# A change to a kernel

A Trainium2 kernel in raw Bass. Each change is traced through the code before it is run; then its result is given, and at the end why.

## The inputs

From the reference program:

~~~python
D_MODEL = 1024
BATCH = 1
SEQ = 256
DEPTH = 4
N_MIXERS = 3
N_META = 16
BLOCK_Q = 128
RMS_EPS = 1e-6
SB_HEADS = 8
SB_HEAD_DIM = D_MODEL // SB_HEADS
SB_SCALE = 1.0 / math.sqrt(SB_HEAD_DIM)
MLA_HEADS = 8
MLA_NOPE_DIM = 128
MLA_ROPE_DIM = 64
MLA_V_DIM = 128
MLA_Q_RANK = 3 * D_MODEL // 8
MLA_KV_RANK = D_MODEL // 4
MLA_SCALE = 1.0 / math.sqrt(MLA_NOPE_DIM + MLA_ROPE_DIM)
ROPE_THETA = 10000.0
RW_HEAD_DIM = 64
RW_HEADS = D_MODEL // RW_HEAD_DIM
RW_DECAY_LORA = 64
RW_A_LORA = 64
RW_GATE_LORA = 160
RW_LN_EPS = 64e-5
D_FF = ((8 * D_MODEL // 3 + 127) // 128) * 128
N_SB = (DEPTH + 2) // 3
N_MLA = (DEPTH + 1) // 3
N_RWKV = DEPTH // 3
kernel_name = 'hybrid_sb_mla_rwkv7_macaron'
_drawn_inputs = setup_inputs
def setup_inputs(seed: int = 0) -> dict:
    key = jax.random.key(seed)
    counter = [0]
    def nxt():
        counter[0] += 1
        return jax.random.fold_in(key, counter[0])
    def nrm(shape, scale):
        return jax.random.normal(nxt(), shape, jnp.float32) * scale
    def gain(shape):
        return 1.0 + nrm(shape, 0.05)
    d = D_MODEL
    mla_in_w = MLA_Q_RANK + MLA_KV_RANK + MLA_ROPE_DIM
    return {
        'x': nrm((BATCH, SEQ, d), 1.0),
        'meta_tokens': nrm((N_META, d), 1.0),
        'norm_gains': gain((DEPTH, 3, 2, d)),
        'ffn_w_in': nrm((DEPTH, 2, d, 2 * D_FF), d ** -0.5),
        'ffn_w_out': nrm((DEPTH, 2, D_FF, d), D_FF ** -0.5),
        'sb_w_in': nrm((N_SB, d, 3 * SB_HEADS * SB_HEAD_DIM), d ** -0.5),
        'sb_w_out': nrm((N_SB, SB_HEADS * SB_HEAD_DIM, d), (SB_HEADS * SB_HEAD_DIM) ** -0.5),
        'mla_w_in': nrm((N_MLA, d, mla_in_w), d ** -0.5),
        'mla_q_norm': gain((N_MLA, MLA_Q_RANK)),
        'mla_kv_norm': gain((N_MLA, MLA_KV_RANK)),
        'mla_w_uq': nrm((N_MLA, MLA_Q_RANK, MLA_HEADS * (MLA_NOPE_DIM + MLA_ROPE_DIM)), MLA_Q_RANK ** -0.5),
        'mla_w_ukv': nrm((N_MLA, MLA_KV_RANK, MLA_HEADS * (MLA_NOPE_DIM + MLA_V_DIM)), MLA_KV_RANK ** -0.5),
        'mla_w_out': nrm((N_MLA, MLA_HEADS * MLA_V_DIM, d), (MLA_HEADS * MLA_V_DIM) ** -0.5),
        'rw_mix': jax.random.uniform(nxt(), (N_RWKV, 6, d), jnp.float32),
        'rw_w_in': nrm((N_RWKV, 3, d, d), d ** -0.5),
        'rw_w0': jax.random.uniform(nxt(), (N_RWKV, d), jnp.float32, -6.0, -1.0),
        'rw_w1': nrm((N_RWKV, d, RW_DECAY_LORA), d ** -0.5),
        'rw_w2': nrm((N_RWKV, RW_DECAY_LORA, d), 0.3 * RW_DECAY_LORA ** -0.5),
        'rw_a0': nrm((N_RWKV, d), 0.1),
        'rw_a1': nrm((N_RWKV, d, RW_A_LORA), d ** -0.5),
        'rw_a2': nrm((N_RWKV, RW_A_LORA, d), 0.3 * RW_A_LORA ** -0.5),
        'rw_g1': nrm((N_RWKV, d, RW_GATE_LORA), d ** -0.5),
        'rw_g2': nrm((N_RWKV, RW_GATE_LORA, d), RW_GATE_LORA ** -0.5),
        'rw_k_k': 0.85 + nrm((N_RWKV, d), 0.05),
        'rw_k_a': gain((N_RWKV, d)),
        'rw_r_k': nrm((N_RWKV, RW_HEADS, RW_HEAD_DIM), 0.1),
        'rw_ln_w': gain((N_RWKV, d)),
        'rw_ln_b': nrm((N_RWKV, d), 0.01),
        'rw_w_out': nrm((N_RWKV, d, d), d ** -0.5),
    }
def setup_inputs(seed=0):
    import zlib
    import numpy as np
    out = dict(_drawn_inputs(seed))
    spreads = {}
    factors = {'rw_w1': 4.462, 'rw_w2': 4.647, 'rw_a0': 2.753, 'rw_ln_b': 8.0}
    for name, (base, spread) in spreads.items():
        noise = np.random.default_rng([zlib.crc32(name.encode()), seed]).standard_normal(out[name].shape)
        drawn = base * np.exp(spread * noise) if base else spread * noise
        out[name] = __import__('jax').numpy.asarray(drawn.astype(out[name].dtype))
    for name, factor in factors.items():
        out[name] = (out[name] * factor).astype(out[name].dtype)
    return out
~~~

## The kernel

This version passes the check below. Parts that the changes do not touch are left out, as marked.

~~~python
from contextlib import ExitStack
import numpy as np
import concourse.bass as bass
from concourse import mybir
from concourse.alu_op_type import AluOpType as ALU
ACT = mybir.ActivationFunctionType
AX = mybir.AxisListType
F32, F32R, BF16 = mybir.dt.float32, mybir.dt.float32r, mybir.dt.bfloat16
P = 128
D = 1024
DT_ = D // P
META, SEQ = 16, 256
L = META + SEQ
DEPTH = 4
# ... lines 15 to 18 left out
RING = 4
# ... lines 20 to 29 left out
LP = 288
# ... lines 31 to 38 left out
        self.name, self.start, self.units, self.blocks, self.array, self.first = name, start, units, blocks, array, first
        self.iters = units // RING
        self.name_key = (name, start)
def sections(plan):
    out, at, seen = [], 0, {}
# ... lines 44 to 65 left out
        self.eng, self.sem, self.n = eng, sem, 0
# ... lines 67 to 70 left out
def build(nc, A, out, layers):
    secs = sections(plan_of(layers))
    ctx = ExitStack()
    with ctx:
        sb = lambda name, shape, dt=F32: ctx.enter_context(nc.sbuf_tensor(name, shape, dt))
        sem = lambda name: ctx.enter_context(nc.semaphore(name))
# ... lines 77 to 81 left out
        sq = sb("sq", [P, 2, L])
        pend, pad1 = sb("pend", [P, DT_, NCH - 1]), sb("pad1", [P, 1])
        acc, std, rstd = sb("acc", [P, L]), sb("std", [P, L]), sb("rstd", [P, L])
        xr = sb("xr", [P, L])
        gains = sb("gains", [P, DEPTH * 6 * DT_])
        NC = A["consts"].shape[1]
        consts = sb("consts", [P, NC])
        bc = lambda cols, width: cols.unsqueeze(2).broadcast_to([P, cols.shape[1], width])
        cbf = sb("cbf", [P, 4 * P + 16], BF16)
        ident, ones = consts[:, 0:P], consts[:, P:2 * P]
# ... lines 92 to 97 left out
        vecs = sb("vecs", [P, A["vecs"].shape[1]])
        bank = [ctx.enter_context(nc.psum_tensor(f"bank{b}", [P, 512], F32)) for b in range(8)]
        with ExitStack() as place:
            ps = lambda name, shape, dt=F32: place.enter_context(nc.sbuf_tensor(name, shape, dt))
            hid_hi, hid_lo = ps("hid_hi", [P, FT, L], F32R), ps("hid_lo", [P, FT, L], F32R)
            gs, up, sg, hid = (ps(n, [P, 2, L]) for n in ("gs", "up", "sg", "hid"))
        with ExitStack() as place:
            ps = lambda name, shape, dt=F32: place.enter_context(nc.sbuf_tensor(name, shape, dt))
            qkv = ps("qkv", [P, 24, L])
            vt = ps("vt", [P, 3, D])
            zraw, zneg, zexp, zln, zsp, prob = (ps(n, [P, 2, CAUSAL]) for n in ("zraw", "zneg", "zexp", "zln", "zsp", "prob"))
        with ExitStack() as place:
            ps = lambda name, shape, dt=F32: place.enter_context(nc.sbuf_tensor(name, shape, dt))
# ... lines 111 to 121 left out
        strict_tail_bf = cbf[:, 4 * P:4 * P + 16]
        with ExitStack() as place:
            ps = lambda name, shape, dt=F32: place.enter_context(nc.sbuf_tensor(name, shape, dt))
            r_, k_, w_, a_, v_ = (ps(n, [P, DT_, LP]) for n in ("r_", "k_", "w_", "a_", "v_"))
            g_ = ps("g_", [P, DT_, L])
            rwc = ps("rwc", [P, A["rwc"].shape[1]])
            with ExitStack() as place2:
                ps = lambda name, shape, dt=F32: place2.enter_context(nc.sbuf_tensor(name, shape, dt))
                xx, lt = ps("xx", [P, DT_, L]), ps("lt", [P, 4, L])
                lr_hi, lr_lo = ps("lr_hi", [P, 4, L], F32R), ps("lr_lo", [P, 4, L], F32R)
            with ExitStack() as place2:
                ps = lambda name, shape, dt=F32: place2.enter_context(nc.sbuf_tensor(name, shape, dt))
                cs, ex, ex2, ex3 = (ps(n, [P, DT_, L]) for n in ("cs", "ex", "ex2", "ex3"))
            with ExitStack() as place2:
                ps = lambda name, shape, dt=F32: place2.enter_context(nc.sbuf_tensor(name, shape, dt))
# ... lines 137 to 140 left out
                with ExitStack() as place3:
                    ps = lambda name, shape, dt=F32: place3.enter_context(nc.sbuf_tensor(name, shape, dt))
                    am, aml, tinv, yl = (ps(n, [TC, 2, LP]) for n in ("am", "aml", "tinv", "yl"))
                    ak, rk = ps("ak", [TC, LP]), ps("rk", [TC, LP])
                with ExitStack() as place3:
                    ps = lambda name, shape, dt=F32: place3.enter_context(nc.sbuf_tensor(name, shape, dt))
                    u_, sa = ps("u_", [TC, 256]), ps("sa", [TC, 3, 256])
                    state, spre = ps("state", [P, 256]), ps("spre", [P, 256])
            with ExitStack() as place2:
                ps = lambda name, shape, dt=F32: place2.enter_context(nc.sbuf_tensor(name, shape, dt))
                yc, ysq, ystd, yrs, yn, yg = (ps(n, [P, 2, L]) for n in ("yc", "ysq", "ystd", "yrs", "yn", "yg"))
        aks, rks = (ak[:, :], yl[:, 0, :]), (rk[:, :], yl[:, 1, :])
        bones = rwc[:, 0:P]
# ... lines 154 to 160 left out
            group_items += [("tok", T, 0), ("tok", T, 1)]
        for pr in range(2):
            group_items += [(x, pr, e) for x in ("A", "Ak", "Rb", "Rk", "akv") for e in range(2)]
            group_items += [("X", pr, e) for e in range(2)]
            for lv in range(1, LEVELS):
# ... lines 166 to 172 stand in the diff
        bank_free = [sem(f"bank_free{b}") for b in range(8)]
        sg_ready, hid_made, hhi_made, hid_ready = sem("sg_ready"), sem("hid_made"), sem("hhi_made"), sem("hid_ready")
        hg_hi_ready, hsq_ready, hacc_ready, hsum_done = (sem(n) for n in ("hg_hi_ready", "hsq_ready", "hacc_ready", "hsum_done"))
        sq_ready, sq_free = sem("sq_ready"), sem("sq_free")
        sum_done, std_ready = sem("sum_done"), sem("std_ready")
        apply_ready, h_ready = sem("apply_ready"), sem("h_ready")
        xf_ready, xhi_ready, x_ready = sem("xf_ready"), sem("xhi_ready"), sem("x_ready")
        kkraw_ready, tile_done = sem("kkraw_ready"), sem("tile_done")
        cbf_ready = sem("cbf_ready")
        act_tile, dve_tile = sem("act_tile"), sem("dve_tile")
        z_ready, zraw_ready, zneg_ready, zexp_ready, zln_ready = sem("z_ready"), sem("zraw_ready"), sem("zneg_ready"), sem("zexp_ready"), sem("zln_ready")
        zsp_ready, r_ready, prob_ready = sem("zsp_ready"), sem("r_ready"), sem("prob_ready")
        o_ready, ohi_ready = sem("o_ready"), sem("ohi_ready")
        vt_done = sem("vt_done")
        rot_ready, rope_ready = sem("rot_ready"), sem("rope_ready")
        zq_ready, ntop_ready, exp_ready, p_ready, pT_done = (sem(n) for n in ("zq_ready", "ntop_ready", "exp_ready", "p_ready", "pT_done"))
        xx_ready, xm_ready, lt_ready, lhi_ready = sem("xx_ready"), sem("xm_ready"), sem("lt_ready"), sem("lhi_ready")
        rwc_loaded, kprime_ready = sem("rwc_loaded"), sem("kprime_ready")
        kksq_ready, kkmax_ready, kkroot_ready, head_sum = (sem(n) for n in ("kksq_ready", "kkmax_ready", "kkroot_ready", "head_sum"))
        cs_ready, csprev_ready, pprev_ready, pinv_ready, pinc_ready = (sem(n) for n in ("cs_ready", "csprev_ready", "pprev_ready", "pinv_ready", "pinc_ready"))
        bonus_ready, ops_ready = sem("bonus_ready"), sem("ops_ready")
        tok_done, gram_done, akv_done, y_done, z_done = (sem(n) for n in ("tok_done", "gram_done", "akv_done", "y_done", "z_done"))
        am_ready, aml_ready = sem("am_ready"), sem("aml_ready")
        u_done, u_ready, sa_done, sa_ready, s_done = (sem(n) for n in ("u_done", "u_ready", "sa_done", "sa_ready", "s_done"))
        spre_ready, state_ready, out_done = sem("spre_ready"), sem("state_ready"), sem("out_done")
        mean_done, yc_ready, ysq_ready, var_done, ystd_ready, yg_ready = (sem(n) for n in ("mean_done", "yc_ready", "ysq_ready", "var_done", "ystd_ready", "yg_ready"))
        dve_chain, act_chain, pool_chain = sem("dve_chain"), sem("act_chain"), sem("pool_chain")
        stored = sem("stored")
        block = ctx.enter_context(nc.Block())
        def rounds(eng, sec, body, ahead, peel=False):
            if peel:
                body(0, lambda s: ahead(sec, 1, s))
            if sec.iters > 1 + peel:
                with eng.Fori(1 if peel else 0, sec.iters - 1) as i:
# ... lines 207 to 212 stand in the diff
            c = ((layer * 3 + sub) * 2 + post) * DT_ + j
            return gains[:, c:c + 1]
        uses_at = {}
# ... lines 216 to 222 stand in the diff
                uses[b] += 1
            def taken(*banks):
                for b in banks:
                    pe.wait_ge(bank_free[b], uses[b] + 1)
            def product(sec, block_of, ready, only=None, each_tile=False, first=None):
                if not only:
                    uses_at[sec.name_key] = list(uses)
                firsts = {}
                for s in range(RING):
# ... lines 232 to 235 left out
                def body(i, ahead):
                    seen = {}
                    for s in range(RING):
                        pe.wait_ge(lo_ready, sec.start + RING * i + s + 1)
# ... lines 240 to 252 left out
                if only is not None:
                    base = list(uses)
                    for b, c in firsts.items():
                        uses[b] = base[b] - c * only
                    body(only, None)
                    for b, c in firsts.items():
                        uses[b] = base[b] + c
                    return
                if first:
                    first(sec)
                rounds_plain(pe, sec, body, 1 if first else 0)
                for b, c in firsts.items():
                    uses[b] += c * sec.iters
            def rounds_plain(eng, sec, body, start=0):
                if sec.iters > 1 + start:
                    with eng.Fori(start, sec.iters) as i:
                        body(i, None)
                else:
                    body(start, None)
            x_parts, hid_parts = (x_hi, x_lo), (hid_hi, hid_lo)
            def x_ready_first(count=DT_, last_slot=0):
                base = n["x"]
                n["x"] += count
# ... lines 276 to 281 stand in the diff
                base = n["x"]
                n["x"] += DT_
                for pair in ((0, 1), (2, 3)):
                    for s in pair:
                        pe.wait_ge(lo_ready, sec.start + s + 1)
                        pe.wait_ge(bank_free[s], uses[s] + 1)
                    for k in range(DT_):
                        if pair[0] == 0:
                            pe.wait_ge(x_ready, base + k + 1)
# ... lines 291 to 304 left out
            def sum_squares(count, b):
                for k in range(count):
                    pe.wait_ge(sq_ready, n["sq"] + 1)
                    nc.tensor.matmul(bank[b][:, 0:L], ones, sq[:, n["sq"] % 2, :], start=(k == 0),
                                     stop=(k == count - 1)).then_inc(sq_free, 1)
# ... lines 310 to 317 stand in the diff
                n["hid"] += FT
                product(next(take), halves, lambda s, k: pe.wait_ge(hid_ready, 2 + base + k + 1) if s < 2 else None)
                sum_output()
            def token_major(src, dst_tokens=(0, P, TAIL)):
                g = 0
                for t0 in dst_tokens:
                    for four in range(2):
                        b = 4 + g % 4
                        claim(b)
                        for q in range(4):
                            last = nc.tensor.transpose(bank[b][:, P * q:P * q + P], src(4 * four + q)[:, t0:t0 + P], ident)
                        last.then_inc(vt_done, 1)
                        g += 1
            def head_output(v, w, b):
                claim(b)
# ... lines 333 to 336 left out
                n["head"] += 1
            def stick_breaking():
                product(next(take), whole, lambda s, k: None, first=first_round)
# ... lines 340 to 342 left out
                base = n["mhead"]
                def scores(hd):
# ... lines 345 to 352 left out
                    nc.tensor.matmul(z[:, 416:432], ident_bf, strict_tail_bf, start=False, stop=True).then_inc(z_ready, 1)
                def suffix_sums(hd):
                    z, y = bank[z_banks[hd % 4]], zsp[:, hd % 2, :]
                    pe.wait_ge(zsp_ready, base + hd + 1)
# ... lines 357 to 362 left out
                pe.wait_ge(cbf_ready, 1)
# ... lines 364 to 379 left out
            def latent_attention():
# ... lines 381 to 395 left out
                base = n["x"]
# ... lines 397 to 403 left out
                product(next(take), of_query, lambda s, k: pe.wait_ge(x_ready, base + k + 1) if s == 0 else None)
# ... lines 405 to 410 left out
                product(next(take), of_key, lambda s, k: pe.wait_ge(x_ready, base + k + 1) if s == 0 else None)
# ... lines 412 to 414 left out
                pe.wait_ge(cbf_ready, 1)
# ... lines 416 to 451 left out
            def time_mixing():
                base = n["x"]
                n["x"] += 3 * DT_
                product(next(take), whole, lambda s, k: pe.wait_ge(x_ready, base + DT_ * min(s, 2) + k + 1) if s < 3 else None)
# ... lines 456 to 463 left out
                def head_sums(tiles, first_bank, banks):
                    for k in tiles:
                        b = first_bank + k % banks
                        claim(b)
                        nc.tensor.matmul(bank[b][:, 0:L], bones, ex[:, k, :], start=True, stop=True).then_inc(head_sum, 1)
                def round_then_sums(sec):
                    first_round(sec, False)
                    pe.wait_ge(rwc_loaded, 16)
                    uses_at["kk"] = list(uses)
                    pe.wait_ge(kksq_ready, 1)
                    head_sums(range(8), 4, 4)
                product(next(take), whole, lambda s, k: None, first=round_then_sums)
                product(next(take), whole, lambda s, k: None, first=lambda sec: first_round(sec, False))
                uses_at["v"] = list(uses)
                pe.wait_ge(bonus_ready, 1)
                head_sums(range(8), 0, 8)
                pe.wait_ge(ops_ready, 1)
                taken(0, 1, 2, 3)
                for grp in range(GROUPS):
                    group(grp)
# ... lines 484 to 491 stand in the diff
                    claim(2 + k % 2)
                    pe.wait_ge(ysq_ready, k + 1)
                    nc.tensor.matmul(bank[2 + k % 2][:, 0:L], bones, ysq[:, k % 2, :], start=True, stop=True).then_inc(var_done, 1)
                base = n["x"]
                n["x"] += DT_
                product(next(take), whole, lambda s, k: pe.wait_ge(x_ready, base + k + 1) if s == 0 else None)
                sum_output()
            def group(grp):
                tiles = (2 * grp, 2 * grp + 1)
                def roll(*key):
                    claim(rolling[key])
                    return bank[rolling[key]]
                for T in range(3):
                    for half, srcs in enumerate(((a_, k_), (v_,))):
                        o = roll("tok", T, half)
                        for x, src in enumerate(srcs):
                            for pp in range(2):
                                last = nc.tensor.transpose(o[0:TC, 256 * x + P * pp:256 * x + P * pp + P],
                                                           src[:, tiles[pp], TC * T:TC * T + TC], ident)
# ... lines 511 to 594 left out
                        last.then_inc(s_done, 1)
                for pp in range(2):
                    for e in range(2):
                        q = 2 * pp + e
                        for T in range(3):
                            c = slice(TC * T, TC * T + TC)
# ... lines 601 to 607 stand in the diff
                    sum_squares(DT_, 5)
                (stick_breaking, latent_attention, time_mixing)[layer % 3]()
                swiglu()
        @block.sync
        def _(sp):
            for b in range(8):
# ... lines 614 to 619 stand in the diff
                if not first:
                    sp.wait_ge(lo_ready, u - RING + 1)
                sp.dma_start(raw[:, s, 0:sec.blocks * P],
# ... lines 623 to 631 stand in the diff
                    with sp.Fori(start, sec.iters) as i:
                        for s in range(RING):
                            load(sec, i, s)
                elif sec.iters > start:
                    for s in range(RING):
                        load(sec, start, s)
                if sec.name == "lora1":
                    sp.wait_ge(unit_used, sec.start)
                    sp.dma_start(rwc[:, :], A["rwc"]).then_inc(rwc_loaded, 16)
            sp.wait_ge(h_ready, DT_ * 3 * len(layers))
            sp.dma_start(out, h[:, :, META:L]).then_inc(stored, 16)
            sp.wait_ge(stored, 16)
# ... lines 644 to 650 stand in the diff
                act.wait_ge(raw_arrived[s], 16 * (sec.start // RING + i + 1))
                if not first:
                    act.wait_ge(unit_used, u - RING + 1)
# ... lines 654 to 660 stand in the diff
                                     scale=(4.0 if doubled else 1.0) / width).then_inc(std_ready, 1)
            def norm_in(tiles, width, wait_tile, parts=True):
                for k, src in enumerate(tiles):
                    wait_tile(k)
                    square(src, n["sq"] + k, n["sq"] + k)
# ... lines 666 to 672 stand in the diff
                    return
                for k in range(k0, k0 + count):
                    n["xf"] += 1
                    act.wait_ge(xf_ready, n["xf"])
                    nc.scalar.activation(x_hi[:, k, :], m[:, k, :], ACT.Copy).then_inc(xhi_ready, 1)
# ... lines 678 to 680 left out
            def gained(layer, sub, first=False):
                for k in range(DT_):
                    if not first:
# ... lines 684 to 686 left out
                nc.scalar.activation(m[:, :, :], h[:, :, :], ACT.Square).then_inc(hsq_ready, 1)
            def input_root():
                n["hsum"] += 1
                act.wait_ge(hsum_done, n["hsum"])
                root(5, D)
# ... lines 692 to 697 stand in the diff
                per, base = (2, n["sq"]) if two else (4, n["sq"])
                def body(i, ahead):
                    for t in range(per):
                        if two:
                            ahead(2 * t)
                        last = 2 * t + 1 if two else t
                        act.wait_ge(unit_used, sec.start + RING * i + last + 1)
                        square(bank[2 * t if two else t][:, 0:L], base + t, base + per * i + t)
                        ahead(last)
                rounds(act, sec, body, split_hi)
                n["sq"] += DT_
            def swiglu():
                sec_in, sec_out = next(take), next(take)
                base, at_start = n["sg"], uses_at[sec_in.name_key]
                def body(i, ahead):
                    first = isinstance(i, int) and i == 0
                    if first:
# ... lines 715 to 718 left out
                    for f in range(2):
                        act.wait_ge(bank_free[2 * f], at_start[2 * f] + i + 2)
                        act.wait_ge(hid_ready, base + 2 * i + f + 1)
                        nc.scalar.activation(sg[:, f, :], gs[:, f, :], ACT.Silu).then_inc(sg_ready, 1)
# ... lines 723 to 730 left out
            def take_o(count):
                act.wait_ge(o_ready, n["head"] + 1)
                nc.scalar.activation(x_hi[:, n["head"] % NH, :], bank[count][:, 0:L], ACT.Copy).then_inc(ohi_ready, 1)
                n["head"] += 1
            def take_values(dst):
                for g in range(0, 6, 2):
                    act.wait_ge(vt_done, n["vt"] + g + 1)
                    nc.scalar.activation(dst[:, g // 2, 0:512], bank[4 + g % 4][:, :], ACT.Copy).then_inc(bank_free[4 + g % 4], 1)
                n["vt"] += 6
            def stick_breaking():
# ... lines 741 to 750 left out
                base = n["mhead"]
                def softplus_parts(hd):
                    z = hd % 2
                    act.wait_ge(zneg_ready, base + hd + 1)
                    nc.scalar.activation(zexp[:, z, :], zneg[:, z, :], ACT.Exp).then_inc(zexp_ready, 1)
                    act.wait_ge(zexp_ready, base + hd + 1)
                    if hd >= 2:
                        act.wait_ge(zsp_ready, base + hd - 1)
                    nc.scalar.activation(zln[:, z, :], zexp[:, z, :], ACT.Ln, bias=one_col).then_inc(zln_ready, 1)
                softplus_parts(0)
                for hd in range(NH + 1):
                    if hd + 1 < NH:
                        softplus_parts(hd + 1)
                    if hd < NH:
                        act.wait_ge(r_ready, base + hd + 1)
                        if hd >= 2:
                            act.wait_ge(o_ready, n["head"])
# ... lines 768 to 829 left out
            def time_mixing():
# ... lines 831 to 852 left out
                def body(i, ahead):
                    for s in range(2):
                        for j in range(DT_):
                            act.wait_ge(tile_done, DT_ * s + j + 1)
                            nc.scalar.activation((w_, a_)[s][:, j, 0:L], bank[j % 4][:, 0:L], ACT.Sigmoid,
                                                 bias=vecs[:, V_W0 + DT_ * s + j:V_W0 + DT_ * s + j + 1]).then_inc(bank_free[j % 4], 1)
# ... lines 859 to 880 left out
                for sec, dst, following_mix in ((sec_k, k_, r_), (sec_r, r_, v_), (sec_v, v_, None)):
                    if sec is sec_k:
                        nc.scalar.preload_act_table(ACT.Exp)
                    def body(i, ahead):
                        for s in range(RING):
                            if i == 1 and s == 3 and following_mix is not None:
                                parts_of_mix(following_mix, sec.start + sec.units)
                            act.wait_ge(unit_used, sec.start + RING * i + s + 1)
                            nc.scalar.activation(dst[:, RING * i + s, 0:L], bank[s][:, 0:L], ACT.Copy).then_inc(bank_free[s], 1)
# ... lines 890 to 893 left out
                for grp in range(GROUPS):
# ... lines 895 to 913 left out
                    for pp in range(2):
                        act.wait_ge(out_done, 2 * grp + pp + 1)
                        nc.scalar.activation(v_[:, 2 * grp + pp, 0:L], bank[pp][:, 0:L], ACT.Copy).then_inc(bank_free[pp], 1)
                nc.scalar.preload_act_table(ACT.Sqrt)
                def head_deviation(k):
                    act.wait_ge(yc_ready, k + 1)
                    nc.scalar.activation(ysq[:, k % 2, :], yc[:, k % 2, :], ACT.Square).then_inc(ysq_ready, 1)
                    act.wait_ge(var_done, k + 1)
                    nc.scalar.activation(ystd[:, k % 2, :], bank[2 + k % 2][:, 0:L], ACT.Sqrt, bias=ln_eps_col).then_inc(ystd_ready, 1)
                head_deviation(0)
                for k in range(DT_):
                    if k + 1 < DT_:
                        head_deviation(k + 1)
                    act.wait_ge(yg_ready, k + 1)
# ... lines 928 to 938 stand in the diff
                    residual_norm_in()
                else:
                    gained(layer, 1)
                (stick_breaking, latent_attention, time_mixing)[layer % 3]()
                gained(layer, 2)
                swiglu()
        @block.gpsimd
        def _(pool):
            n = dict(apply=0, xhi=0)
            take = iter(secs)
            def split_lo(sec, i, s, first=False):
                u = sec.start + RING * i + s
                pool.wait_ge(hi_ready, u + 1)
                w = slice(0, sec.blocks * P)
                nc.gpsimd.tensor_tensor(w_lo[:, s, w], raw[:, s, w], w_hi[:, s, w], ALU.subtract).then_inc(lo_ready, 1)
            def split_section():
                def body(i, ahead):
                    for s in range(RING):
# ... lines 957 to 963 left out
            def low_parts(count, k0=0):
                for k in range(k0, k0 + count):
                    n["xhi"] += 1
                    pool.wait_ge(xhi_ready, n["xhi"])
                    nc.gpsimd.tensor_tensor(x_lo[:, k, :], m[:, k, :], x_hi[:, k, :], ALU.subtract).then_inc(x_ready, 1)
            def low_parts_of(src, ring=DT_):
                for k in range(DT_):
                    n["xhi"] += 1
                    pool.wait_ge(xhi_ready, n["xhi"])
                    nc.gpsimd.tensor_tensor(x_lo[:, k, :], src[:, k % ring, 0:L], x_hi[:, k, :], ALU.subtract).then_inc(x_ready, 1)
            def time_mixing():
                for src in (w_, a_, g_):
                    low_parts_of(src)
                def body(i, ahead):
                    for s in range(RING):
                        pool.wait_ge(lhi_ready, s + 1)
                        nc.gpsimd.tensor_tensor(lr_lo[:, s, :], lt[:, s, :], lr_hi[:, s, :], ALU.subtract).then_inc(bank_free[s], 1)
# ... lines 981 to 999 left out
                for grp in range(GROUPS):
                    for pr in range(2):
                        for lv in range(1, LEVELS):
                            for e in range(2):
                                at = 4 * grp + 2 * pr
                                pool.wait_ge(am_ready, at + e + 1)
                                if lv > 1 or grp or pr:
                                    pool.wait_ge(y_done, (LEVELS - 1) * at + 2 * (lv - 2) + e + 1)
                                nc.gpsimd.tensor_tensor(t3(aml[:, e, :]), t3(am[:, e, :]), tri3(m_level[lv]),
                                                        ALU.mult).then_inc(aml_ready, 1)
# ... lines 1010 to 1019 left out
            for at, layer in enumerate(layers):
# ... lines 1021 to 1034 left out
                else:
                    time_mixing()
                add_residual()
                split_section()
                split_section()
                add_residual()
# ... lines 1041 to 1047 stand in the diff
                dve.wait_ge(std_ready, n["std"])
                steps.link(nc.vector.reciprocal(dst, std[:, :]))
            def low_part(layer, sub, k):
                n["gained"] += 1
                n["x"] += 1
                dve.wait_ge(hg_hi_ready, n["gained"])
                nc.vector.scalar_tensor_tensor(x_lo[:, k, :], h[:, k, :], gain(layer, sub, 0, k), x_hi[:, k, :], ALU.mult,
                                               ALU.subtract).then_inc(x_ready, 1)
            def input_norm():
                n["hsq"] += 1
                dve.wait_ge(hsq_ready, n["hsq"])
                nc.vector.tensor_reduce(acc[:, :], m[:, :, :].rearrange("p t l -> p l t"), AX.X, ALU.add).then_inc(hacc_ready, 1)
                inverse_root(xr[:, :])
            def normed(dst, b, ins_scale=None):
                if ins_scale:
                    last = nc.vector.scalar_tensor_tensor(dst, bank[b][:, 0:L], ins_scale, xr[:, :], ALU.mult, ALU.mult)
                else:
                    last = nc.vector.tensor_tensor(dst, bank[b][:, 0:L], xr[:, :], ALU.mult)
                last.then_inc(bank_free[b], 1)
            def norm_in(tiles, gain_of, k0=0):
                inverse_root()
                n["xf"] += len(tiles)
                n["x"] += len(tiles)
                for k, src in enumerate(tiles):
                    nc.vector.scalar_tensor_tensor(m[:, k0 + k, :], src, gain_of(k), rstd[:, :], ALU.mult,
                                                   ALU.mult).then_inc(xf_ready, 1)
            def last_product(sec, layer, sub, then=None):
                two = sec.units == 2 * DT_
                per, base = (2 if two else 4), n["sq"]
                steps.link(nc.vector.memset(acc[:, :], 0.0))
                def body(i, ahead):
                    for t in range(per):
# ... lines 1080 to 1089 stand in the diff
                                                   ALU.mult).then_inc(apply_ready, 1)
                    if then and k >= LAG:
                        low_part(*then, k - LAG)
                if then:
                    for k in range(DT_ - LAG, DT_):
                        low_part(*then, k)
                    input_norm()
            def swiglu(layer, sub, then):
                sec_in, sec_out = next(take), next(take)
                base, at_start = n["sg"], uses_at[sec_in.name_key]
                def body(i, ahead):
                    for f in range(2):
                        k = base + 2 * i + f
                        dve.wait_ge(unit_used, sec_in.start + RING * i + 2 * f + 1)
                        normed(gs[:, f, :], 2 * f)
                        dve.wait_ge(unit_used, sec_in.start + RING * i + 2 * f + 2)
# ... lines 1106 to 1108 left out
                        nc.vector.tensor_tensor(hid[:, f, :], sg[:, f, :], up[:, f, :], ALU.mult).then_inc(hid_made, 1)
                        dve.wait_ge(hid_made, k + 1)
                        nc.vector.tensor_copy(hid_hi[:, 2 * i + f, :], hid[:, f, :]).then_inc(hhi_made, 1)
                        dve.wait_ge(hhi_made, k + 1)
                        nc.vector.tensor_tensor(hid_lo[:, 2 * i + f, :], hid[:, f, :], hid_hi[:, 2 * i + f, :],
                                                ALU.subtract).then_inc(hid_ready, 1)
# ... lines 1115 to 1117 left out
            def take_o(b):
                dve.wait_ge(ohi_ready, n["head"] + 1)
                hd = n["head"] % NH
                nc.vector.tensor_tensor(x_lo[:, hd, :], bank[b][:, 0:L], x_hi[:, hd, :], ALU.subtract).then_inc(bank_free[b], 1)
                n["head"] += 1
            def take_values(dst):
                for g in range(1, 6, 2):
                    dve.wait_ge(vt_done, n["vt"] + g + 1)
                    nc.vector.tensor_copy(dst[:, g // 2, 512:1024], bank[4 + g % 4][:, :]).then_inc(bank_free[4 + g % 4], 1)
                n["vt"] += 6
            def stick_breaking(layer):
                sec_q, sec_kv, sec_out = next(take), next(take), next(take)
                for sec, at, scale in ((sec_q, 0, SB_SCALE), (sec_kv, 8, None)):
                    def body(i, ahead):
                        for s in range(RING):
                            dve.wait_ge(unit_used, sec.start + RING * i + s + 1)
# ... lines 1134 to 1136 left out
                base = n["mhead"]
                def softplus(hd):
                    z = hd % 2
                    dve.wait_ge(z_ready, base + hd + 1)
                    if hd >= 2:
                        dve.wait_ge(zsp_ready, base + hd - 1)
                    nc.vector.tensor_copy(zraw[:, z, :], bank[z_banks[hd % 4]][:, 0:CAUSAL]).then_inc(zraw_ready, 1)
                    dve.wait_ge(zraw_ready, base + hd + 1)
                    if hd >= 2:
                        dve.wait_ge(zexp_ready, base + hd - 1)
                    nc.vector.scalar_tensor_tensor(zneg[:, z, :], zraw[:, z, :], -1.0, zraw[:, z, :], ALU.mult,
                                                   ALU.min).then_inc(zneg_ready, 1)
                    dve.wait_ge(zln_ready, base + hd + 1)
                    if hd >= 2:
                        dve.wait_ge(r_ready, base + hd - 1)
# ... lines 1152 to 1165 left out
            def latent_attention(layer):
# ... lines 1167 to 1177 left out
                for t in range(5):
                    b, src = 4 + t % 4, (qr[:, t, :] if t < 4 else lat[:, 5, :])
# ... lines 1180 to 1217 left out
            def mix_tile(k, which, dst):
                dve.wait_ge(xx_ready, k + 1)
                nc.vector.scalar_tensor_tensor(dst[:, k, 0:L], xx[:, k, :], vecs[:, V_MIX + DT_ * which + k:V_MIX + DT_ * which + k + 1],
                                               m[:, k, :], ALU.mult, ALU.add).then_inc(xm_ready, 1)
            def time_mixing(layer):
# ... lines 1223 to 1226 left out
                for step in range(DT_ + 2):
                    if step < DT_:
                        nc.vector.scalar_tensor_tensor(m[:, step, :], h[:, step, :], gain(layer, 1, 0, step), rstd[:, :], ALU.mult,
                                                       ALU.mult).then_inc(xf_ready, 1)
                    if 1 <= step <= DT_:
                        k = step - 1
                        dve.wait_ge(xf_ready, n["xf"] + k + 1)
# ... lines 1234 to 1249 left out
                def written(after):
                    for b in range(4):
                        dve.wait_ge(bank_free[b], uses_at[after][b] + 1)
# ... lines 1253 to 1259 left out
                nc.vector.tensor_tensor(ex3[:, :, :], cs[:, :, :], w_[:, :, 0:L], ALU.subtract).then_inc(csprev_ready, 1)
# ... lines 1261 to 1265 left out
                nc.vector.tensor_tensor(m[:, :, :], k_[:, :, 0:L], wide(V_KK), ALU.mult).then_inc(kkraw_ready, 1)
                dve.wait_ge(kkraw_ready, 1)
                nc.vector.scalar_tensor_tensor(k_[:, :, 0:L], ex2[:, :, :], 1.0, k_[:, :, 0:L], ALU.add,
                                               ALU.mult).then_inc(kprime_ready, 1)
# ... lines 1270 to 1273 left out
                dve.wait_ge(bank_free[7], uses_at["kk"][7] + 3)
# ... lines 1275 to 1281 left out
                for k in range(DT_):
                    last = nc.vector.scalar_tensor_tensor(ex[:, k, :], r_[:, k, 0:L], one(V_RK + k), k_[:, k, 0:L], ALU.mult, ALU.mult)
# ... lines 1284 to 1286 left out
                steps.link(nc.vector.scalar_tensor_tensor(w_[:, :, 0:L], m[:, :, :], -1.0, ex3[:, :, :], ALU.mult, ALU.mult))
                steps.link(nc.vector.tensor_tensor(a_[:, :, 0:L], a_[:, :, 0:L], m[:, :, :], ALU.mult))
                dve.wait_ge(pinv_ready, 1)
                steps.link(nc.vector.tensor_tensor(a_[:, :, 0:L], a_[:, :, 0:L], ex2[:, :, :], ALU.mult))
                steps.link(nc.vector.tensor_tensor(k_[:, :, 0:L], k_[:, :, 0:L], ex2[:, :, :], ALU.mult))
                dve.wait_ge(pinc_ready, 1)
                steps.link(nc.vector.tensor_tensor(r_[:, :, 0:L], r_[:, :, 0:L], cs[:, :, :], ALU.mult))
                nc.vector.tensor_copy(pend[:, :, :], cs[:, :, TC - 1:TC * (NCH - 1):TC]).then_inc(ops_ready, 1)
                written("v")
                for k in range(DT_):
                    dve.wait_ge(head_sum, DT_ + k + 1)
                    nc.vector.scalar_tensor_tensor(m[:, k, :], bank[k][:, 0:L], 64.0, v_[:, k, 0:L], ALU.mult,
                                                   ALU.mult).then_inc(bank_free[k], 1)
                for grp in range(GROUPS):
# ... lines 1301 to 1307 stand in the diff
                    if k + 1 < DT_:
                        centre(k + 1)
# ... lines 1310 to 1317 stand in the diff
                    if n["x"] + n["xm"] + k >= 2:
                        dve.wait_ge(x_ready, n["x"] + n["xm"] + k - 1)
                    nc.vector.tensor_tensor(yg[:, e, :], yn[:, e, :], g_[:, k, :], ALU.mult).then_inc(yg_ready, 1)
                n["x"] += n["xm"] + DT_
                last_product(sec_out, layer, 1, (layer, 2))
            def group(grp):
# ... lines 1324 to 1327 left out
                for pr in range(2):
                    at = 4 * grp + 2 * pr
                    take3 = lambda x, e: t3(bank[rolling[x, pr, e]][0:TC, 0:LP])
                    free = lambda ins, x, e: ins.then_inc(bank_free[rolling[x, pr, e]], 1)
                    for e in range(2):
                        dve.wait_ge(gram_done, 4 * at + e + 1)
                        nc.vector.tensor_tensor(t3(am[:, e, :]), take3("A", e), tri3(m_lower), ALU.mult).then_inc(am_ready, 1)
                        dve.wait_ge(am_ready, at + e + 1)
                        steps.link(nc.vector.tensor_tensor(t3(tinv[:, e, :]), t3(am[:, e, :]), tri3(m_level[0]), ALU.mult))
                        free(nc.vector.tensor_tensor(t3(tinv[:, e, :]), t3(tinv[:, e, :]), tri3(ident[0:TC, 0:TC]), ALU.add), "A", e)
                    for kind, (x, dst, mask) in enumerate((("Ak", aks, m_upper), ("Rb", (rb[:, 2 * pr, :], rb[:, 2 * pr + 1, :]), m_upper_eq),
                                                           ("Rk", rks, m_upper_eq))):
                        for e in range(2):
                            dve.wait_ge(gram_done, 4 * at + 2 * (kind + 1) + e + 1)
                            free(nc.vector.tensor_tensor(t3(dst[e]), take3(x, e), tri3(mask), ALU.mult), x, e)
                    for e in range(2):
                        q = 2 * pr + e
                        dve.wait_ge(akv_done, 2 * (at + e) + 1)
# ... lines 1346 to 1363 left out
                for c in range(NCH):
# ... lines 1365 to 1367 left out
                    if c < NCH - 1:
                        dve.wait_ge(s_done, (NCH - 1) * grp + c + 1)
                        dve.wait_ge(spre_ready, (NCH - 1) * grp + c + 1)
                        for q in range(4):
                            f, col = slice(64 * (q % 2), 64 * (q % 2) + 64), slice(64 * q, 64 * q + 64)
# ... lines 1373 to 1386 stand in the diff
                swiglu(layer, 2, (layers[at + 1], 0) if at + 1 < len(layers) else None)
def units(w, blocks):
    n = w.shape[0] // blocks
    return np.ascontiguousarray(w.reshape(n, blocks, P, P).transpose(0, 2, 1, 3)).reshape(n, P, blocks * P)
def blocks_of(w):
# ... lines 1392 to 1462 left out
def kernel(**inputs):
# ... lines 1464 to 1467 left out
    A = {k[3:]: nc.dram_tensor(k, v.shape, F32, kind="ExternalInput").ap() for k, v in given.items()}
# ... lines 1469 to 1473 left out
~~~

## The check

Each version is built for the chip and then run in the instruction-level simulator with its race detector on. The run must end, and the outputs must be finite and agree with the reference within bounds. A version can fail by a data race, a semaphore race, a deadlock, NaN or inf, wrong values, a read of memory that it has not written, or a refusal by the build. The simulator fills memory that was never written with NaN and refuses most reads of bytes that still belong to an earlier tile.

## Change 1, to the kernel above

~~~diff
--- before.py
+++ after.py
@@ -166,7 +166,7 @@
                 group_items += [("Y", pr, lv, e) for e in range(2)]
                 group_items += [(x, pr, lv, e) for e in range(2) for x in (("Z", "ZT") if lv < LEVELS - 1 else ("Z",))]
         rolling = {key: 2 + at % 6 for at, key in enumerate(group_items)}
-        loaded = sem("loaded")
+        loaded, consts_loaded = sem("loaded"), sem("consts_loaded")
         raw_arrived = [sem(f"raw_arrived{s}") for s in range(RING)]
         hi_ready, lo_ready = sem("hi_ready"), sem("lo_ready")
         unit_used = sem("unit_used")
@@ -207,6 +207,7 @@
                     body(i, lambda s: ahead(sec, i + 1, s))
             after = following[sec.name_key]
             body(sec.iters - 1, lambda s: ahead(after, 0, s) if after else None)
+        mean_banks = (0, 1, 4)
         z_banks = (4, 5, 0, 1)
         following = {s.name_key: t for s, t in zip(secs, secs[1:] + [None])}
         def gain(layer, sub, post, j):
@@ -216,7 +217,7 @@
         @block.tensor
         def _(pe):
             uses = [0] * 8
-            n = dict(x=0, hid=0, sq=0, head=0, mhead=0, vt=0, hsum=0)
+            n = dict(x=0, hid=0, sq=0, head=0, mhead=0, vt=0, hsum=0, kept=0)
             take = iter(secs)
             def claim(b):
                 pe.wait_ge(bank_free[b], uses[b] + 1)
@@ -276,6 +277,8 @@
                 return lambda s, k: pe.wait_ge(x_ready, base + k + 1) if s <= last_slot else None
             def input_sum():
                 n["hsum"] += 1
+                if n["hsum"] == 1:
+                    pe.wait_ge(consts_loaded, 32)
                 pe.wait_ge(hacc_ready, n["hsum"])
                 nc.tensor.matmul(bank[5][:, 0:L], ones, acc[:, :], start=True, stop=True).then_inc(hsum_done, 1)
             def first_round(sec, behind_norm=True):
@@ -310,8 +313,11 @@
                     n["sq"] += 1
             def sum_output():
                 n["sq"] += DT_
-                pe.wait_ge(sq_free, 2 + n["sq"])
-                nc.tensor.matmul(bank[4][:, 0:L], ones, acc[:, :], start=True, stop=True).then_inc(sum_done, 1)
+                pe.wait_ge(sq_free, 1 + n["sq"] - n["kept"])
+                nc.tensor.matmul(bank[4][:, 0:L], ones, acc[:, :], start=True, stop=False)
+                pe.wait_ge(sq_ready, n["sq"])
+                nc.tensor.matmul(bank[4][:, 0:L], ones, sq[:, (n["sq"] - 1) % 2, :], start=False, stop=True).then_inc(sum_done, 1)
+                n["kept"] += 1
             def swiglu():
                 product(next(take), whole, lambda s, k: None, first=first_round)
                 base = n["hid"]
@@ -484,8 +490,8 @@
                 uses_at["ln"] = list(uses)
                 for k in range(DT_ + 1):
                     if k < DT_:
-                        claim(k % 2)
-                        nc.tensor.matmul(bank[k % 2][:, 0:L], bones, v_[:, k, 0:L], start=True, stop=True).then_inc(mean_done, 1)
+                        claim(mean_banks[k % 3])
+                        nc.tensor.matmul(bank[mean_banks[k % 3]][:, 0:L], bones, v_[:, k, 0:L], start=True, stop=True).then_inc(mean_done, 1)
                     if k == 0:
                         continue
                     k -= 1
@@ -601,7 +607,6 @@
                             last = nc.tensor.matmul(bank[pp][64 * e:64 * e + 64, c], sa[:, T, 64 * q:64 * q + 64], rb[:, q, c],
                                                     start=False, stop=(e == 1 and T == 2), skip_group_check=True)
                     last.then_inc(out_done, 1)
-            pe.wait_ge(loaded, 64)
             for at, layer in enumerate(layers):
                 swiglu()
                 if layer % 3 == 2:
@@ -614,6 +619,7 @@
                 sp.sem_inc(bank_free[b], 1)
             sp.sem_inc(sq_free, 2)
             sp.sem_inc(hid_ready, 2)
+            sp.dma_start(gains[:, :], A["gains"]).then_inc(loaded, 16)
             sp.dma_start(h[:, :, :], A["h0"]).then_inc(loaded, 16)
             def load(sec, i, s, first=False):
                 u = sec.start + RING * i + s
@@ -623,9 +629,8 @@
                              A[sec.array][sec.first + RING * i + s, :, :]).then_inc(raw_arrived[s], 16)
             for s in range(RING):
                 load(secs[0], 0, s, first=True)
-            sp.dma_start(gains[:, :], A["gains"]).then_inc(loaded, 16)
-            sp.dma_start(consts[:, :], A["consts"]).then_inc(loaded, 16)
-            sp.dma_start(vecs[:, :], A["vecs"]).then_inc(loaded, 16)
+            sp.dma_start(consts[:, :], A["consts"]).then_inc(consts_loaded, 16)
+            sp.dma_start(vecs[:, :], A["vecs"]).then_inc(consts_loaded, 16)
             for sec in secs:
                 start = 1 if sec.start == 0 else 0
                 if sec.iters - start > 1:
@@ -644,7 +649,7 @@
         @block.scalar
         def _(act):
             steps = Steps(act, act_chain)
-            n = dict(sq=0, sg=0, norm=0, xf=0, h=0, hid=0, head=0, mhead=0, vt=0, hsum=0)
+            n = dict(sq=0, sg=0, norm=0, xf=0, h=0, hid=0, head=0, mhead=0, vt=0, hsum=0, kept=0)
             take = iter(secs)
             def split_hi(sec, i, s, first=False):
                 u = sec.start + RING * i + s
@@ -654,7 +659,7 @@
                 nc.scalar.activation(w_hi[:, s, 0:sec.blocks * P], raw[:, s, 0:sec.blocks * P],
                                      ACT.Copy).then_inc(hi_ready, 1)
             def square(src, k, at):
-                act.wait_ge(sq_free, at + 1)
+                act.wait_ge(sq_free, at + 1 - n["kept"])
                 nc.scalar.activation(sq[:, k % 2, :], src, ACT.Square).then_inc(sq_ready, 1)
             def root(b, width, doubled=False):
                 nc.scalar.activation(std[:, :], bank[b][:, 0:L], ACT.Sqrt, bias=eps4_col if doubled else eps_col,
@@ -666,7 +671,7 @@
                 n["sq"] += len(tiles)
                 finish_norm(len(tiles), width, n["sq"], parts=parts)
             def finish_norm(count, width, squares, k0=0, b=5, parts=True):
-                act.wait_ge(sq_free, 2 + squares)
+                act.wait_ge(sq_free, 2 + squares - n["kept"])
                 root(b, width)
                 if not parts:
                     n["xf"] += count
@@ -692,6 +697,7 @@
             def norm_out(half):
                 n["norm"] += 1
                 act.wait_ge(sum_done, n["norm"])
+                n["kept"] += 1
                 root(4, D, half)
             def squares_of(sec):
                 two = sec.units == 2 * DT_
@@ -928,11 +934,11 @@
                     nc.scalar.activation(x_hi[:, k, :], yg[:, k % 2, :], ACT.Copy).then_inc(xhi_ready, 1)
                 squares_of(sec_out)
                 norm_out(False)
-            for s in range(RING):
-                split_hi(secs[0], 0, s, first=True)
             for at, layer in enumerate(layers):
                 if at == 0:
-                    act.wait_ge(loaded, 64)
+                    act.wait_ge(loaded, 32)
+                    for s in range(RING):
+                        split_hi(secs[0], 0, s, first=True)
                 gained(layer, 0, at == 0)
                 swiglu()
                 if layer % 3 == 2:
@@ -1041,7 +1047,7 @@
         @block.vector
         def _(dve):
             steps = Steps(dve, dve_chain)
-            n = dict(sq=0, sg=0, std=0, head=0, mhead=0, vt=0, xf=0, x=0, gained=0, hsq=0)
+            n = dict(sq=0, sg=0, std=0, head=0, mhead=0, vt=0, xf=0, x=0, gained=0, hsq=0, kept=0)
             take = iter(secs)
             def inverse_root(dst=rstd[:, :]):
                 n["std"] += 1
@@ -1080,10 +1086,13 @@
                         b = 2 * t if two else t
                         dve.wait_ge(sq_ready, base + per * i + t + 1)
                         nc.vector.tensor_copy(m[:, per * i + t, :], bank[b][:, 0:L]).then_inc(bank_free[b], 1)
-                        dve.wait_ge(sq_free, base + per * i + t + 2)
+                        if isinstance(i, int) and i == sec.iters - 1 and t == per - 1:
+                            continue
+                        dve.wait_ge(sq_free, base + per * i + t + 2 - n["kept"])
                         nc.vector.tensor_tensor(acc[:, :], acc[:, :], sq[:, (base + t) % 2, :], ALU.add).then_inc(sq_free, 1)
                 rounds(dve, sec, body, lambda *a: None)
                 n["sq"] += DT_
+                n["kept"] += 1
                 inverse_root()
                 for k in range(DT_):
                     nc.vector.scalar_tensor_tensor(m[:, k, :], m[:, k, :], gain(layer, sub, 1, k), rstd[:, :], ALU.mult,
@@ -1301,7 +1310,7 @@
                     group(grp)
                 def centre(k):
                     dve.wait_ge(mean_done, k + 1)
-                    nc.vector.tensor_tensor(yc[:, k % 2, :], v_[:, k, 0:L], bank[k % 2][:, 0:L], ALU.subtract).then_inc(yc_ready, 1)
+                    nc.vector.tensor_tensor(yc[:, k % 2, :], v_[:, k, 0:L], bank[mean_banks[k % 3]][:, 0:L], ALU.subtract).then_inc(yc_ready, 1)
                 centre(0)
                 for k in range(DT_):
                     e = k % 2
@@ -1310,8 +1319,8 @@
                     dve.wait_ge(ystd_ready, k + 1)
                     steps.link(nc.vector.reciprocal(yrs[:, e, :], ystd[:, e, :]))
                     nc.vector.scalar_tensor_tensor(yn[:, e, :], yc[:, e, :], one(V_LNW + k), yrs[:, e, :], ALU.mult,
-                                                   ALU.mult).then_inc(bank_free[e], 1)
-                    dve.wait_ge(bank_free[e], uses_at["ln"][e] + 2 + k // 2)
+                                                   ALU.mult).then_inc(bank_free[mean_banks[k % 3]], 1)
+                    dve.wait_ge(bank_free[mean_banks[k % 3]], uses_at["ln"][mean_banks[k % 3]] + 2 + k // 3)
                     nc.vector.scalar_tensor_tensor(yn[:, e, :], yn[:, e, :], one(V_LNB + k), m[:, k, :], ALU.add,
                                                    ALU.add).then_inc(bank_free[2 + e], 1)
                     dve.wait_ge(bank_free[2 + e], uses_at["ln"][2 + e] + 2 + k // 2)
@@ -1373,14 +1382,15 @@
                             last = nc.vector.scalar_tensor_tensor(state[f, col], bank[4][f, col], pend[f, 2 * grp + q // 2, c:c + 1],
                                                                   spre[f, col], ALU.mult, ALU.add)
                         last.then_inc(state_ready, 1)
-            dve.wait_ge(loaded, 64)
-            for k, src in ((0, ident), (1, consts[:, 4 * P:5 * P]), (2, consts[:, 5 * P:6 * P]), (3, consts[:, 6 * P:7 * P])):
-                nc.vector.tensor_copy(cbf[:, P * k:P * k + P], src)
-            nc.vector.tensor_copy(strict_tail_bf, consts[:, 7 * P:7 * P + 16]).then_inc(cbf_ready, 1)
+            dve.wait_ge(loaded, 32)
             for at, layer in enumerate(layers):
                 if at == 0:
                     for k in range(DT_):
                         low_part(layer, 0, k)
+                    dve.wait_ge(consts_loaded, 32)
+                    for k, src in ((0, ident), (1, consts[:, 4 * P:5 * P]), (2, consts[:, 5 * P:6 * P]), (3, consts[:, 6 * P:7 * P])):
+                        nc.vector.tensor_copy(cbf[:, P * k:P * k + P], src)
+                    nc.vector.tensor_copy(strict_tail_bf, consts[:, 7 * P:7 * P + 16]).then_inc(cbf_ready, 1)
                     input_norm()
                 swiglu(layer, 0, (layer, 1) if layer % 3 != 2 else None)
                 (stick_breaking, latent_attention, time_mixing)[layer % 3](layer)
~~~

### Trace

1. Hunks in order.
   - `consts_loaded` is a new semaphore beside `loaded`.
   - `mean_banks = (0, 1, 4)` is a new tuple in `build`'s scope.
   - PE gets `kept=0`.
   - `input_sum` waits `consts_loaded` 32 on its first call.
   - `sum_output` becomes two matmuls into `bank[4]`, the second reading an `sq` slot. The waits are `sq_free` 1+n−kept and `sq_ready` n.
   - The RWKV means rotate over banks 0, 1, 4.
   - PE's `loaded` 64 wait goes.
   - SP issues gains and h on `loaded`, and consts and vecs on `consts_loaded`.
   - ACT: `square`, `finish_norm` subtract `kept`; `norm_out` bumps it. `split_hi` moves behind `loaded` 32.
   - DVE: `last_product` skips the last add into `acc`. `centre` and the `yn` release follow `mean_banks`. The `cbf` copies move behind the first `low_part`s.

2. Loads. Two DMAs of 16 feed `loaded`, and its waits ask for 32, the full sum. The same holds for `consts_loaded`. The Trainium skill's DMA page warns that only the full count shows all data landed; partial sums of two transfers are not used here. ACT's first work, `gained(layer, 0, True)` and the split of `raw`, needs gains, h and `raw_arrived[s]`. DVE's `low_part` reads h and `gain(...)`, behind `loaded` 32. These hold.

3. Question: does anything read consts or vecs before `consts_loaded`? On PE `ones` is first read in `input_sum`, which now waits. The earlier rounds of the first product use x and w parts only, as far as printed. On ACT, `eps_col` is read by `root`; the first call is `input_root`, after `hsum_done`, whose matmul follows PE's wait. DVE waits `consts_loaded` 32 before the `cbf` copies. `cbf_ready` still follows the last copy, and PE waits on it before the bf16 operands. ACT's `vecs` come in layer 2, behind those chains. No early reader is visible.

4. Could the moved order hang? SP issues gains, h, four raw loads, consts and vecs with no wait before them. ACT waits only on the first two, then splits. DVE's `low_part` needs `hg_hi_ready` from `gained`, then consts, then `hsq_ready`. PE's `hacc_ready` follows. There is no cycle.

5. `sq_free` arithmetic. It starts at 2. The first `last_product` (8 squares, n=0, kept=0) now yields 7 increments: total 9. PE's `n["sq"]` is 8, and it waits 1+8−0 = 9, exactly after the seventh add. The old wait was 10. DVE's add for index t waits t+2: index 0 waits 2, index 6 waits 8, each being all earlier adds. Index 7 is skipped by `isinstance(i, int) and i == sec.iters - 1 and t == per - 1`. `rounds` calls the last body with the plain integer `sec.iters - 1`, and looped trips stop at `iters - 1`, so only the eighth is skipped, with per=2 (4 trips) or per=4 (2 trips).

6. Is the eighth square complete when PE reads it? `pe.wait_ge(sq_ready, n["sq"])` waits 8, and ACT increments once per square. The slot is (8−1)%2 = 1, and `square` wrote index 7 at 7%2 = 1. They match. The two matmuls form one group, start=True then start=False, with no other PE write to bank 4 between them.

7. Next section, kept=1, base 8. ACT index 8 waits 8+1−1 = 8, but the count is already 9. Does that loose wait let ACT overwrite a live slot? ACT has passed `sum_done` in `norm_out`, so all 7 adds and the kept-square matmul are done. Index 9 (slot 1, the kept one) waits 9, also met and safe for the same reason. Index 10 waits 10, which needs the release of index 8. DVE's first add waits 8+2−1 = 9, which is right. PE then waits 1+16−1 = 16 = 9+7. With `norm_in` squares in between, PE's `sum_squares` releases one per square, and `finish_norm` waits 2+squares−kept, the exact total. At the last section the same relation holds, one lost increment per `kept` on each side. Each engine bumps it once per output norm: PE at the end of `sum_output`, ACT after `sum_done`, DVE after `rounds`. Hidden direct waits on `sq_free`, if any, cannot be judged.

8. `acc` reuse: the next `memset(acc)` or `tensor_reduce` into `acc` comes after `inverse_root`, which waits `std_ready`, after `sum_done`. Bank 4 is written slightly earlier than before (after seven adds), but behind all product matmuls on PE, which write banks 0 to 3, so this does not disturb it.

9. Means. PE: k=0 claims bank 0, k=1 bank 1, k=2 bank 4, k=3 bank 0. Question: did the old claim also order ACT's copies into `v_`? Yes: those copies increment `bank_free[pp]`, pp 0 and 1. Now k=2 claims bank 4, which says nothing about `v_`. But PE's in-order waits for banks 0 and 1 at k=0, 1 already cover the last group's two copies, and hence all earlier ones. The read of `v_[:, 2]` is covered.

10. Bank counts. With U = `uses_at["ln"][b]`, the count before is U+1. The release of tile k brings bank b to U+2+k//3: k=0 gives U+2, k=3 U+3, k=6 U+4 on bank 0; k=2, 5 on bank 4 give U+2, U+3; k=7 on bank 1 gives U+4. DVE's wait matches. Bank 4's balance after the groups depends partly on unprinted lines. Its printed state reads end before PE can use the last `state`, and `rolling` banks are released through `bank_free`. Nothing printed leaves it unbalanced.

11. Lost pacing: mean(2) no longer waits for yn(0). Can `yc` be overwritten early? `centre(2)` runs at k=1 on DVE, after DVE's explicit wait on the release by yn(0), and after `ystd_ready` 1, which follows ACT's square of tile 0. `ysq` is guarded by `var_done`. For `ystd`, the reciprocal is linked before yn, and the next write needs `yc_ready` of k+2. Deadlock: var(k) follows mean(k+1), which needs yn(k−2); that needs var(k−2). It advances. Var banks 2 and 3 are disjoint from 0, 1, 4.

12. After the loop, `sum_output` writes bank 4 without a claim. PE has waited on `x_ready` for all 8 tiles, which follows tile 7's `yg`, past DVE's read of bank 4 for k=5. Closed.

13. The riskiest new access is PE's read of the kept `sq` slot against ACT's next squares, closed by `act.wait_ge(sum_done, n["norm"])`. The remaining doubt is in unprinted waits. A pass is forecast.

Verdict before the run: it passes the check (chance of passing: 87 in 100).

### Result

The version passed the check.

## Why change 1 passed

A near version deadlocked:

~~~text
DeadlockException: Deadlock detected!
simulate(): machine quiescent with 37 timeline(s) still parked — deadlock:
  core 0 I-10790: parked on SemWait { wait: SyncWait { sync_type: semaphore, id: 126, ant_name: Some("sq_free"), wait_mode: sem_ge_imm, wait_value: Some(13), wait_reg: None }, receive_overhead_ns: 8 }
  core 0 I-1139: parked on SemWait { wait: SyncWait { sync_type: semaphore, id: 126, ant_name: Some("sq_free"), wait_mode: sem_ge_imm, wait_value: Some(16), wait_reg: None }, receive_overhead_ns: 29 }
[cut]
~~~

From that version to this one:

~~~diff
--- before.py
+++ after.py
@@ -1087,5 +1087,5 @@
                         dve.wait_ge(sq_ready, base + per * i + t + 1)
                         nc.vector.tensor_copy(m[:, per * i + t, :], bank[b][:, 0:L]).then_inc(bank_free[b], 1)
-                        if isinstance(i, int) and t == per - 1:
+                        if isinstance(i, int) and i == sec.iters - 1 and t == per - 1:
                             continue
                         dve.wait_ge(sq_free, base + per * i + t + 2 - n["kept"])
~~~

The fragile place is the `sq_free` count after the last square of each output section is kept out of `acc`. PE, ACT and DVE each subtract exactly one per section through `n["kept"]`, so exactly one of the eight DVE adds may be missing. That rule comes from the code. The line that keeps it is `if isinstance(i, int) and i == sec.iters - 1 and t == per - 1:`.

The near version lacked `i == sec.iters - 1`. A section with `per` 4 has two trips, and the first comes from `Fori(0, 1)`. What `Fori` yields for one trip is not printed, but the message fits a plain integer 0, with which that version's code skips index 3 as well as index 7.

Take the second output section, with base 8, `kept` 1 and a count of 9 left by the first. Indices 0, 1 and 2 bring it to 12. Index 4 then waits 8+4+0+2-1 = 13, and PE's `sum_output` waits 1+16-1 = 16. The message shows waits on `sq_free` of 13 and 16. I-1139 is likely PE. I-10790 is likely ACT's square of index 5, which waits 13+1-1 = 13, though DVE's add of index 4 also waits 13.

In the passing version only index 7 is skipped: 9+7 = 16, and PE proceeds.

The trace in hindsight. The forecast was right. Step 5 decided it: it quoted the three-part condition and found that only the eighth add is skipped, for both four trips and two. Step 7 carried the count into the second section, with PE's wait at 16 = 9+7. Step 3 rested partly on unprinted lines for the first product, step 7 on there being no hidden `sq_free` wait, and step 10 on bank 4's balance after the groups. The pass settles these for the simulator; the order on a chip is not run.

To carry over. When one increment per section is dropped and later waits are lowered by a counter, check that the skip fires exactly once per section for every trip count, including a loop of one trip, whose index may be a plain integer.
